# A change to a kernel

A Trainium2 kernel in raw Bass. Each change is traced through the code before it is run; then its result is given, and at the end why.

## The inputs

From the reference program:

~~~python
D_MODEL = 1024
BATCH = 1
SEQ = 1024
DEPTH = 1
RET_HEADS = 4
RET_DK = 128
RET_DV = 256
RET_CHUNK = 128
RET_QK = RET_HEADS * RET_DK
RET_V = RET_HEADS * RET_DV
ROPE_BASE = 10000.0
CONV_WIDTH = 1024
CONV_K = 3
IN_SPLITS = (RET_QK, RET_QK, RET_V, RET_V, CONV_WIDTH, CONV_WIDTH, CONV_WIDTH, D_MODEL, D_MODEL)
IN_WIDTH = 2 * RET_QK + 2 * RET_V + 3 * CONV_WIDTH + 2 * D_MODEL
PEER_HEADS = 8
PEER_NKEYS = 128
PEER_NEXPERTS = PEER_NKEYS * PEER_NKEYS
PEER_QDIM = 256
PEER_HALF = PEER_QDIM // 2
PEER_TOPK = 16
PEER_TOK_BLOCK = 128
PLE_DIM = 256
EPS = 1e-6
kernel_name = "hybrid_retention_shortconv_peer_block"
_drawn_inputs = setup_inputs
def setup_inputs(seed: int = 0) -> dict:
    key = jax.random.key(seed)
    ks = jax.random.split(key, 24)
    f32 = jnp.float32
    nrm = lambda k, shape, scale: jax.random.normal(k, shape, f32) * scale
    return {
        "x": nrm(ks[0], (BATCH, SEQ, D_MODEL), 1.0),
        "p": nrm(ks[1], (DEPTH, BATCH, SEQ, PLE_DIM), 1.0),
        "g_mix": 1.0 + nrm(ks[2], (DEPTH, D_MODEL), 0.01),
        "w_in": nrm(ks[3], (DEPTH, D_MODEL, IN_WIDTH), D_MODEL ** -0.5),
        "conv_w": nrm(ks[4], (DEPTH, CONV_K, CONV_WIDTH), CONV_K ** -0.5),
        "conv_b": nrm(ks[5], (DEPTH, CONV_WIDTH), 0.01),
        "w_ret_up": nrm(ks[6], (DEPTH, RET_V, D_MODEL), RET_V ** -0.5),
        "w_conv_up": nrm(ks[7], (DEPTH, CONV_WIDTH, D_MODEL), CONV_WIDTH ** -0.5),
        "w_out": nrm(ks[8], (DEPTH, D_MODEL, D_MODEL), D_MODEL ** -0.5),
        "g_ffn": 1.0 + nrm(ks[9], (DEPTH, D_MODEL), 0.01),
        "w_peer_q": nrm(ks[10], (DEPTH, D_MODEL, PEER_HEADS * PEER_QDIM), D_MODEL ** -0.5),
        "peer_k1": nrm(ks[11], (DEPTH, PEER_HEADS, PEER_NKEYS, PEER_HALF), PEER_HALF ** -0.5),
        "peer_k2": nrm(ks[12], (DEPTH, PEER_HEADS, PEER_NKEYS, PEER_HALF), PEER_HALF ** -0.5),
        "peer_u": nrm(ks[13], (DEPTH, PEER_NEXPERTS, D_MODEL), D_MODEL ** -0.5),
        "peer_v": nrm(ks[14], (DEPTH, PEER_NEXPERTS, D_MODEL), 0.5),
        "g_ple": 1.0 + nrm(ks[15], (DEPTH, D_MODEL), 0.01),
        "w_ple_proj": nrm(ks[16], (DEPTH, PLE_DIM, D_MODEL), PLE_DIM ** -0.5),
        "w_ple_gate": nrm(ks[17], (DEPTH, D_MODEL, D_MODEL), D_MODEL ** -0.5),
        "g_final": 1.0 + nrm(ks[18], (D_MODEL,), 0.01),
    }
def setup_inputs(seed=0):
    import zlib
    import numpy as np
    out = dict(_drawn_inputs(seed))
    spreads = {}
    factors = {'conv_b': 3.753, 'g_ffn': 2.716, 'g_ple': 8.0, 'g_final': 5.812}
    for name, (base, spread) in spreads.items():
        noise = np.random.default_rng([zlib.crc32(name.encode()), seed]).standard_normal(out[name].shape)
        drawn = base * np.exp(spread * noise) if base else spread * noise
        out[name] = __import__('jax').numpy.asarray(drawn.astype(out[name].dtype))
    for name, factor in factors.items():
        out[name] = (out[name] * factor).astype(out[name].dtype)
    return out
~~~

## The kernel

This version passes the check below. Parts that the changes do not touch are left out, as marked.

~~~python
from contextlib import ExitStack
import numpy as np
import concourse.bass as bass
from concourse import mybir
F32 = mybir.dt.float32
F32R = mybir.dt.float32r
BF16 = mybir.dt.bfloat16
U32 = mybir.dt.uint32
ALU = mybir.AluOpType
ACT = mybir.ActivationFunctionType
AX_X = mybir.AxisListType.X
P = 128
D = 1024
T = 1024
DC = D // P
HALF = 512
HEADS, DK, DV = 4, 128, 256
CHUNK = 128
NCH = T // CHUNK
PH, NKEYS, TOPK = 8, 128, 16
TT = T // P
PLE = 256
EPS = 1e-6
LOWEST = -3.0e38
NE = NKEYS
R_PAIR = 0
M1_PAIR = R_PAIR + 3 * HEADS
C_PAIR = M1_PAIR + DC
M2_PAIR = C_PAIR + 3 * DC // 2
O_PAIR = M2_PAIR + DC
Q_PAIR = O_PAIR + DC // 2
A_PAIR = Q_PAIR + PH
B_PAIR = A_PAIR + NE // 2
P_PAIR = B_PAIR + NE // 2
F_PAIR = P_PAIR + 1
PAIRS = F_PAIR + DC // 2
P_TILE = 2 * B_PAIR
F_TILE = P_TILE + 2
P_MAIN = B_PAIR
F_MAIN = P_MAIN + DC // 2
NS = 2
TS = NS * P
TDN = T - TS
ND = TT - NS
HD = TDN // 2
TB = 32
NBLK = TDN // TB
EG = 4
NGRP = NE // EG
LEAD = 16
SPAN = 18
RINGS = 4
UDOTS = NS * P
DOTS = 2 * UDOTS
FIRST_GATHER = 4
A_DOTS = 2 * (NE - FIRST_GATHER)
B_DOTS = 9
FULL = ((0, 0, HALF), (HALF, HALF, HALF))
DENSE = ((0, TS, HD), (HALF, TS + HD, HD))
FIRST_HEAD = [("kT", 1), ("scores", 0), ("v0", 0), ("v1", 1), ("kv0", 0), ("kv1", 1)]
HEAD = [("o0", 0), ("o1", 1), ("mean", 0), ("kT", 1), ("scores", 0), ("var", 1), ("v0", 0),
        ("v1", 1), ("kv0", 0), ("kv1", 1)]
LAST = [("o0", 0), ("o1", 1), ("mean", 0), ("var", 1)]
class Scratch:
    def __init__(self, uses, filled, before):
        self.uses, self.filled0, self.before = uses, filled, before
    def at(self, name):
        return [n for n, _ in self.uses].index(name)
    def slot(self, name):
        return self.uses[self.at(name)][1]
    def filled(self, name):
        return self.filled0 + self.at(name) + 1
    def free(self, name):
        s = self.slot(name)
        return self.before[s] + sum(1 for _, x in self.uses[:self.at(name)] if x == s) + 1
    def drained(self, name):
        return self.free(name) + 1
def retention_scratch(h):
    if isinstance(h, int) and h == 0:
        return Scratch(FIRST_HEAD, 1, (1, 0))
    uses = LAST if isinstance(h, int) and h == HEADS else HEAD
    return Scratch(uses, 1 + 6 + 10 * (h - 1), (1 + 3 + 5 * (h - 1), 3 + 5 * (h - 1)))
SCRATCH_R = (1 + 3 + 5 * (HEADS - 1) + 2, 3 + 5 * (HEADS - 1) + 2)
FILLED_R = sum(SCRATCH_R)
NORM1 = Scratch([("stat", 0)], FILLED_R, SCRATCH_R)
def query_scratch(h):
    return Scratch([("s0", 1), ("s1", 1)], FILLED_R + 1 + 2 * h, (SCRATCH_R[0] + 1, SCRATCH_R[1] + 1 + 2 * h))
FILLED_Q = FILLED_R + 1 + 2 * PH
NORM2 = Scratch([("stat", 0)], FILLED_Q, (SCRATCH_R[0] + 1, 0))
NORM3 = Scratch([("stat", 0)], FILLED_Q + 1, (SCRATCH_R[0] + 2, 0))
class Steps:
    def __init__(self, eng, sem):
        self.eng, self.sem, self.n, self.k = eng, sem, 0, 0
    def mark(self, ins):
        ins.then_inc(self.sem, 1)
        self.n, self.k = self.n + 1, self.k + 1
    def then(self, ins):
        self.mark(ins)
        self.eng.wait_ge(self.sem, self.n)
    def enter(self, i, per):
        saved = (self.n, self.k)
        self.n, self.k = self.n + i * per, 0
        return saved, per
    def leave(self, entered, turns):
        (n, k), per = entered
        assert self.k == per, (self.k, per)
        self.n, self.k = n + turns * per, k + turns * per
def build(nc, x_t, p_t, stream, u_rows, v_rows, key_t, gains, conv_c, rope, head_c, shape_c, out_t,
          score_d, act_d, gate_d):
    with ExitStack() as ctx:
        def sem(name):
            return ctx.enter_context(nc.semaphore(name))
        def psum(name):
            return ctx.enter_context(nc.psum_tensor(name, [P, 2 * HALF], F32))
        base = (nc.sbuf_base + 31) // 32 * 32
        def region(start):
            at = [start]
            def lay(name, shape, dt):
                t = nc.alloc_sbuf_tensor_at(name, shape, dt, offset=at[0])
                size = int(np.prod(shape[1:])) * (2 if dt == BF16 else 4)
                at[0] += (size + 31) // 32 * 32
                return t
            return lay
        K4 = 4096
        set1 = base
        set2 = set1 + 16 * K4
        res0 = set2 + 16 * K4
        ring0 = res0 + 8 * K4
        tmp0 = ring0 + 6 * K4
        const0 = tmp0 + 5 * K4
        lay = region(const0)
# ... lines 132 to 141 left out
        lay = region(ring0)
# ... lines 143 to 145 left out
        lay = region(set1)
        a_hi = lay("a_hi", [P, DC, T], F32R)
        a_lo = lay("a_lo", [P, DC, T], F32R)
        lay = region(set2)
        mix_hi = lay("mix_hi", [P, DC, T], F32R)
        mix_lo = lay("mix_lo", [P, DC, T], F32R)
        lay = region(res0)
        res = lay("res", [P, DC, T], F32)
        lay = region(tmp0)
        nt0 = lay("nt0", [P, T], F32)
        rowb = lay("rowb", [P, 4, T], F32)
        sqb = rowb[:, 0:2, :]
        nt1 = rowb[:, 2, :]
        nt2 = rowb[:, 3, :]
        lay = region(tmp0)
        sg = lay("sg", [P, T], F32)
        pbuf = lay("pbuf", [P, T + 2], F32)
        z = lay("z", [P, T], F32)
        lay = region(tmp0)
        atok1 = lay("atok1", [P, D], F32)
        rows = [lay(f"rows{b}", [P, D], F32) for b in range(RINGS)]
        lay = region(set2)
        cos = lay("cos", [P, T], F32)
        sin = lay("sin", [P, T], F32)
        kT = lay("kT", [P, T], F32)
        qT = lay("qT", [P, T], F32)
        swapped = lay("swapped", [P, T], F32)
        vrow = lay("vrow", [P, T], F32)
        ktok = lay("ktok", [P, NCH, DK], F32)
        vtok = lay("vtok", [P, NCH, DV], F32)
# ... lines 176 to 181 left out
        lay = region(set1)
# ... lines 183 to 197 left out
        lay = region(set1 + 14 * K4)
# ... lines 199 to 201 left out
        lay = region(set1 + 2 * K4)
# ... lines 203 to 224 left out
        lay = region(set2 + 14 * K4)
        p_raw = lay("p_raw", [P, 2, T], F32)
        lay = region(set1)
# ... lines 228 to 231 left out
        lay = region(set2)
# ... lines 233 to 239 left out
        tile_done = sem("tile_done")
# ... lines 241 to 278 left out
        picked_ready = sem("picked_ready")
        idx_ready = sem("idx_ready")
        sel_filled = sem("sel_filled")
        sel_drained = sem("sel_drained")
        hot_made = sem("hot_made")
        oh_act = sem("oh_act")
        oh_dve = sem("oh_dve")
        gates_filled = sem("gates_filled")
        gates_drained = sem("gates_drained")
        rows_in = [sem(f"rows_in{b}") for b in range(RINGS)]
        dot_done = sem("dot_done")
        s_gelu = sem("s_gelu")
        s_ready = sem("s_ready")
        s_out = sem("s_out")
        s_turned = sem("s_turned")
        s_added = sem("s_added")
        act_st = [sem("act_st0"), sem("act_st1")]
        gate_st = [sem("gate_st0"), sem("gate_st1")]
        p_in = [sem("p_in0"), sem("p_in1")]
# ... lines 298 to 314 left out
        def _(sp):
            def load(pair, s):
                sp.dma_start(raw[:, s, :], stream[bass.ds(2 * pair + s, 1)].rearrange("a p n -> p (a n)")) \
                    .then_inc(raw_in[s], 16)
            for c in range(DC):
                sp.dma_start(res[:, c, :], x_t[c * P:(c + 1) * P, :]).then_inc(x_in[c], 16)
            load(0, 0)
            sp.dma_start(gain[:, :, :], gains).then_inc(consts_in, 16)
# ... lines 323 to 333 left out
            for s in range(2):
                sp.wait_ge(tile_split, 2 * B_PAIR + s - 1)
                load(B_PAIR, s)
            with sp.Fori(1, NE // 2 + 1) as i:
# ... lines 338 to 344 left out
            for c in range(DC):
                sp.wait_ge(out_ready, c + 1)
                sp.dma_start(out_t[c * P:(c + 1) * P, :], res[:, c, :]).then_inc(out_st, 16)
            sp.wait_ge(out_st, 16 * DC)
        @block.gpsimd
        def _(pool):
            def split(pair, s, tile, peeled):
                pool.wait_ge(raw_in[s], 16 * pair + 16)
                if not peeled:
                    pool.wait_ge(tile_done, tile - 1)
                pool.sem_inc(passed_pool, 1)
                pool.tensor_copy(w_hi[:, s, :], raw[:, s, :]).then_inc(hi_made, 1)
                pool.wait_ge(hi_made, tile + 1)
                pool.tensor_tensor(w_lo[:, s, :], raw[:, s, :], w_hi[:, s, :].bitcast(F32), ALU.subtract) \
                    .then_inc(tile_split, 1)
            def odd_rows(norm, first, dst_lo, dst_hi):
                for c in range(1, DC, 2):
                    pool.wait_ge(row_hi, first + c + 1)
                    pool.tensor_tensor(dst_lo[:, c, :], rowb[:, c % 4, :], dst_hi[:, c, :].bitcast(F32),
                                       ALU.subtract).then_inc(norm_lo[1], 1)
# ... lines 365 to 369 left out
                    split(pair, s, 2 * pair + s, False)
            odd_rows(1, 3 * DC, mix_lo, mix_hi)
            with pool.Fori(Q_PAIR + 1, A_PAIR) as pair:
                for s in range(2):
                    split(pair, s, 2 * pair + s, False)
            def gather(k):
                t, n = divmod(k % UDOTS, P)
                if n == 0 and k < UDOTS:
                    pool.wait_ge(idx_ready, t + 1)
                if k >= RINGS:
                    pool.wait_ge(dot_done, k - RINGS + 1)
                table = u_rows if k < UDOTS else v_rows
                pool.indirect_dma_start(rows[k % RINGS][:, :], None, table[:, :],
                                        bass.IndirectOffsetOnAxis(ap=s_idx[:, t, n:n + 1], axis=0)) \
                    .then_inc(rows_in[k % RINGS], 16)
            for e in range(NE):
                split(A_PAIR + e // 2, e % 2, 2 * A_PAIR + e, False)
                if e >= FIRST_GATHER:
                    for i in range(2):
                        gather(2 * (e - FIRST_GATHER) + i)
            k = A_DOTS
            for n in range(NE):
                pool.wait_ge(v_hi_made, n + 1)
                pool.tensor_tensor(v_lo[n // EG % 2][:, n % EG, :], raw[:, n % 2, :],
                                   v_hi[n // EG % 2][:, n % EG, :].bitcast(F32), ALU.subtract).then_inc(v_split, 1)
                if n >= EG:
                    for _ in range(min(3 if n % EG == EG - 1 else 2, DOTS - k)):
                        gather(k)
                        k += 1
            assert k == DOTS
            pool.wait_ge(h_ready, NE)
            for s in range(2):
                split(P_PAIR, s, P_TILE + s, False)
            for s in range(2):
                split(F_PAIR, s, F_TILE + s, False)
            odd_rows(2, 4 * DC + 2, b_lo, b_hi)
            with pool.Fori(1, DC // 2) as i:
                for s in range(2):
                    split(F_PAIR + i, s, F_TILE + 2 * i + s, False)
        @block.tensor
        def _(pe):
            def tile_mm(tile, use, s, rhs_hi, rhs_lo, ready=None, norm=None, amid=None, parts=FULL):
                pe.wait_ge(tile_split, tile + 1)
                pe.wait_ge(main_drained[s], use + 1)
                for c in range(DC):
# ... lines 415 to 420 left out
                    for wt, rows in ((w_hi, rhs_hi), (w_hi, rhs_lo), (w_lo, rhs_hi)):
                        for dst, src, n in parts:
                            last = pe.matmul(main[s][:, dst:dst + n],
# ... lines 424 to 426 left out
                                             stop=(c == DC - 1 and wt is w_lo))
                last.then_inc(tile_done, 1)
            def fill(m, name):
                pe.wait_ge(scr_drained[m.slot(name)], m.free(name))
                return scr[m.slot(name)]
            def column_mean(m, name, ones, rows):
                slot = fill(m, name)
                for half in range(2):
                    last = pe.matmul(slot[:, half * HALF:(half + 1) * HALF], ones[:, :],
                                     rows[:, half * HALF:(half + 1) * HALF], start=True, stop=True)
                last.then_inc(scr_filled, 1)
# ... lines 438 to 447 left out
            def out_part(m, h, e):
                slot = fill(m, f"o{e}")
                for n in range(NCH):
                    dst = slot[:, n * CHUNK:(n + 1) * CHUNK]
                    last = pe.matmul(dst, vtok[:, n, e * P:(e + 1) * P], sdec[:, n, :],
                                     start=True, stop=(n == 0))
                    if n:
                        last = pe.matmul(dst, state[:, n - 1, e * P:(e + 1) * P],
                                         qT[:, n * CHUNK:(n + 1) * CHUNK], start=False, stop=True)
                last.then_inc(scr_filled, 1)
            def to_tokens(m, name, rows):
                slot = fill(m, name)
                for n in range(NCH):
                    last = pe.transpose(slot[:, n * P:(n + 1) * P], rows[:, n * P:(n + 1) * P], ident[:, :])
                last.then_inc(scr_filled, 1)
# ... lines 463 to 511 left out
            def variance():
                pe.wait_ge(ysqsum_ready, HEADS)
                column_mean(m, "var", ones_v, nt2)
# ... lines 515 to 541 left out
            def key_scores(h, s):
                m = query_scratch(h)
                pe.wait_ge(main_drained[s], Q_PAIR + h + 2)
                slot = fill(m, f"s{s}")
                for t in range(TT):
                    last = pe.matmul(slot[:, t * P:(t + 1) * P], qrow[:, s, t * P:(t + 1) * P],
                                     keys[:, bass.ds(2 * h + s, 1), :].rearrange("p a n -> p (a n)"),
                                     start=True, stop=True)
                last.then_inc(scr_filled, 1)
            def queries(h, first=False):
                tile_mm(2 * (Q_PAIR + h), Q_PAIR + h, 0, mix_hi, mix_lo, norm=1 if first else None)
                if not first:
                    key_scores(h - 1, 1)
                tile_mm(2 * (Q_PAIR + h) + 1, Q_PAIR + h, 1, mix_hi, mix_lo)
                key_scores(h, 0)
# ... lines 557 to 576 left out
            def select(j):
                pe.wait_ge(picked_ready, j + 1)
                pe.wait_ge(gates_drained, 32 * j + 2)
                for k in range(3):
                    last = pe.transpose(scr[1][:, k * P:(k + 1) * P], picked[:, k, :], ident[:, :])
                last.then_inc(sel_filled, 1)
            def expert_tile(pair, s):
                tile_mm(2 * pair + s, pair, s, mix_hi, mix_lo, parts=DENSE)
# ... lines 585 to 654 left out
        def _(act):
            def square(i, src, peeled=False):
                if not peeled:
                    act.wait_ge(sq_added, i - 1)
                act.activation(sqb[:, i % 2, :] if isinstance(i, int) else None, src, ACT.Square) \
                    .then_inc(sq_done, 1)
            def rough_rstd(slot, done, count):
                act.activation(nt0[:, :], slot[:, :], ACT.Ln, bias=eps_t[:, 0:1]).then_inc(done, 1)
                act.wait_ge(done, count + 1)
                act.activation(nt0[:, :], nt0[:, :], ACT.Exp, scale=-0.5).then_inc(done, 1)
            def norm_std(m, count):
                act.wait_ge(scr_filled, m.filled("stat"))
                rough_rstd(scr[0], std_done, 2 * count)
            def hi_rows(dst, norm):
                for c in range(DC):
                    act.wait_ge(row_made, norm * DC + c + 1)
                    act.copy(dst[:, c, :], rowb[:, c % 4, :]).then_inc(row_hi, 1)
# ... lines 672 to 685 left out
            def ret_hi(cs):
                for c in cs:
                    act.wait_ge(ret_ready, 2 * (c // 2) + 3)
                    act.copy(mix_hi[:, c, :], res[:, c, :]).then_inc(row_hi, 1)
            def head(h, first=False, last=False):
# ... lines 691 to 720 left out
                if not last:
# ... lines 722 to 731 left out
                    act.copy(vtok[:, :, P:DV], scr[1][:, :].rearrange("p (n k) -> p n k", n=NCH)) \
                        .then_inc(scr_drained[1], 1)
                    act.wait_ge(tile_done, 6 * h + 6)
                    act.activation(g[:, 1, :], main[1][:, :], ACT.Sigmoid).then_inc(sig_ready, 1)
            head(0, first=True)
# ... lines 737 to 740 left out
            with act.Fori(0, DC) as n:
                act.wait_ge(tile_done, 2 * (M1_PAIR + n) + 1)
                act.wait_ge(merged_done, n + 1)
                act.activation(sg[:, :], main[0][:, :], ACT.Sigmoid).then_inc(main_drained[0], 1)
            with act.Fori(0, DC // 2) as i:
                for k in range(2):
                    pair = C_PAIR + 3 * i + (3 * k) // 2
                    s = k
                    act.wait_ge(tile_done, 2 * pair + s + 1)
                    act.wait_ge(merged_done, DC + 2 * i + k + 1)
                    act.copy(sg[:, :], main[s][:, :]).then_inc(main_drained[s], 1)
# ... lines 752 to 754 left out
            with act.Fori(0, DC) as n:
                act.wait_ge(tile_done, 2 * (M2_PAIR + n) + 1)
                act.wait_ge(merged_done, 2 * DC + n + 1)
                act.activation(sg[:, :], main[0][:, :], ACT.Sigmoid).then_inc(main_drained[0], 1)
            for c in range(DC):
                act.wait_ge(merged_done, 2 * DC + c + 2)
                act.copy(a_hi[:, c, :], res[:, c, :]).then_inc(row_hi, 1)
            for c in range(DC):
                act.wait_ge(row_lo, DC + c + 1)
                act.dma_start(res[:, c, :], x_t[c * P:(c + 1) * P, :]).then_inc(x_in[c], 16)
            with act.Fori(0, DC // 2) as i:
                for s in range(2):
                    act.wait_ge(main_drained[s], O_PAIR + i + 2)
                    act.wait_ge(sq_added, DC + 2 * i + s - 1)
                    act.activation(sqb[:, s, :], res[:, bass.ds(2 * i + s, 1), :].rearrange("p a t -> p (a t)"),
                                   ACT.Square).then_inc(sq_done, 1)
            norm_std(NORM1, 1)
            act.dma_start(keys[:, :, :], key_t).then_inc(keys_in, 16)
            hi_rows(mix_hi, 1)
            act.wait_ge(row_turned, DC)
            act.copy(atok1[:, :], scr[1][:, :]).then_inc(scr_drained[1], 1)
            def query(h, s):
                act.wait_ge(tile_done, 2 * (Q_PAIR + h) + s + 1)
                act.copy(qrow[:, s, :], main[s][:, :]).then_inc(main_drained[s], 1)
            def scores_out(h, s):
                m = query_scratch(h)
                act.wait_ge(scr_filled, m.filled(f"s{s}"))
                act.wait_ge(score_st[s], 16 * h + 16)
                act.wait_ge(head_ranked, h + 1)
                act.copy(stage[:, s, :], scr[1][:, :]).then_inc(scr_drained[1], 1)
                act.wait_ge(scr_drained[1], m.drained(f"s{s}"))
                act.dma_start(score_d[:, :, bass.ds(2 * h + s, 1), :].rearrange("t p a n -> p t (a n)"),
                              stage[:, s, TS:T].rearrange("p (t n) -> p t n", t=ND)).then_inc(score_st[s], 16)
# ... lines 788 to 796 left out
            def softmax(n, values):
                act.wait_ge(tops_ready, n + 1)
                act.activation(values[:, :, :], values[:, :, :], ACT.Exp).then_inc(exp_done, 1)
            def load_scores(j):
                act.dma_start(scores[:, :, :], score_d[j].rearrange("p h n -> p h n")).then_inc(score_in, 16)
            for s in range(2):
                act.wait_ge(score_st[s], 16 * PH + 16)
# ... lines 804 to 806 left out
            def gelu(e):
                s = e % 2
                act.wait_ge(tile_done, 2 * A_PAIR + e + 1)
                act.wait_ge(act_st[s], 16 * (e // 2) + 16)
                act.activation(actb[:, s, :].rearrange("p (a t) -> p a t", a=2),
                               main[s][:, :].rearrange("p (a t) -> p a t", a=2)[:, :, 0:HD], ACT.Gelu) \
                    .then_inc(main_drained[s], 1)
                act.wait_ge(main_drained[s], A_PAIR + e // 2 + 2)
                act.dma_start(act_d[e], actb[:, s, :]).then_inc(act_st[s], 16)
            def weigh_hots(m):
                j, q = divmod(m, 16)
                gates = (gate_hi[j % 2][:, :].bitcast(F32), packed[j % 2][:, 2, :])
                for w in range(2):
                    act.wait_ge(hot_made, 2 * m + w + 1)
                    for k in range(4):
                        col = 8 * q + 4 * w + k
                        for lo in range(1 + w):
                            ins = act.activation(mix_lo[:, 4 * w + k, lo * P:(lo + 1) * P],
                                                 mix_hi[:, 4 * w + k, 0:P].bitcast(F32), ACT.Copy,
                                                 scale=gates[lo][:, col:col + 1])
                    ins.then_inc(oh_act, 1)
            def gates_out(m):
                block = m // 4
# ... lines 830 to 842 left out
            def sparse_gelu(t):
                act.wait_ge(dot_done, P * (t + 1))
                if t + 1 < NS:
                    act.copy(scr[0][:, :], atok1[:, :]).then_inc(atok_in, 1)
                act.activation(s_dot[:, t, :], s_dot[:, t, :], ACT.Gelu).then_inc(s_gelu, 1)
            def load_act(b, k):
                u = b % 2
                act.dma_start(h32[u][:, k, :], act_d[EG * b + k]).then_inc(act_in[k], 16)
            def load_gates(b, dst):
                act.dma_start(dst[:, :, :, :].rearrange("p b e t -> p b (e t)"),
                              gate_d[:, :, EG * b:EG * (b + 1), :].rearrange("b p e t -> p b (e t)")) \
                    .then_inc(gate_ins, 16)
            def v_cast(n):
                b, k = divmod(n, EG)
                act.wait_ge(raw_in[n % 2], 16 * (B_PAIR + n // 2) + 16)
                act.copy(v_hi[b % 2][:, k, :], raw[:, n % 2, :]).then_inc(v_hi_made, 1)
            def h_cast(b, k):
                act.wait_ge(h32_ready, EG * b + k + 1)
                act.copy(h_hi[b % 2][:, k, :], h32[b % 2][:, k, :]).then_inc(hhi_ready, 1)
            half_way = FIRST_GATHER + P // 2 - 1
            for e in range(NE):
                gelu(e)
                j, k = divmod(e - LEAD, SPAN)
                if e == half_way:
                    sparse_gelu(0)
                if e == LEAD - 1:
                    softmax(NS, sel_v[0])
                    load_scores(1)
                if 0 <= j < ND:
# ... lines 872 to 879 left out
                if e == NE - 5:
                    for k in range(EG):
                        load_act(0, k)
                if e == NE - 4:
                    for q in gate_st:
                        act.wait_ge(q, 16 + 16 * (NBLK // 2))
                    load_gates(0, gate_first)
                if e == NE - 2:
                    v_cast(0)
            for k in range(EG):
                h_cast(0, k)
            act.wait_ge(tile_done, 2 * B_PAIR)
            load_gates(1, gate_in)
            for k in range(EG):
                load_act(1, k)
            v_cast(1)
            v_cast(2)
            v_cast(3)
            for b in range(NGRP - 1):
                act.wait_ge(b_filled, DC * b + 8)
                if b == 1:
                    sparse_gelu(1)
                if b:
                    for k in range(EG):
                        load_act(b + 1, k)
                for k in range(EG):
                    v_cast(EG * (b + 1) + k)
                    h_cast(b + 1, k)
                if b + 2 < NGRP:
                    load_gates(b + 2, gate_in)
            for t in range(NS):
                act.wait_ge(dot_done, UDOTS + P * (t + 1))
            act.wait_ge(dot_done, DOTS)
            for t in range(NS):
                act.copy(rows[t][:, :], scr[t][:, :]).then_inc(s_out, 1)
            for c in range(2):
                act.dma_start(p_raw[:, c, :], p_t[c * P:(c + 1) * P, :]).then_inc(p_in[c], 16)
# ... lines 917 to 920 left out
            def ple_out(n):
                s = n % 2
                if n % 4 == 3:
                    act.wait_ge(tile_done, P_TILE + n // 4 + 1)
                else:
                    act.wait_ge(ple_filled, n - n // 4 + 1)
                act.copy(ple[:, n, :], main[s][:, :]).then_inc(main_drained[s], 1)
# ... lines 928 to 952 left out
        def _(dve):
            steps = Steps(dve, dve_step)
            def add_square(i, first, s):
                dve.wait_ge(sq_done, i + 1)
                if first:
                    dve.tensor_copy(nt2[:, :], sqb[:, s, :]).then_inc(sq_added, 1)
                else:
                    dve.wait_ge(sq_added, i)
                    dve.tensor_tensor(nt2[:, :], nt2[:, :], sqb[:, s, :], ALU.add).then_inc(sq_added, 1)
            def newton(slot, rough, rough_done, drained, value):
                dve.wait_ge(rough, rough_done - 1)
                dve.tensor_scalar(nt1[:, :], slot[:, :], -0.5, -0.5 * EPS, ALU.mult, ALU.add).then_inc(drained, 1)
                dve.wait_ge(rough, rough_done)
                steps.then(dve.tensor_tensor(nt2[:, :], nt0[:, :], nt0[:, :], ALU.mult))
                dve.wait_ge(drained, value)
                steps.then(dve.tensor_tensor(nt2[:, :], nt2[:, :], nt1[:, :], ALU.mult))
                steps.then(dve.scalar_tensor_tensor(nt0[:, :], nt2[:, :], 1.5, nt0[:, :], ALU.add, ALU.mult))
            def norm_rstd(m, count):
                newton(scr[0], std_done, 2 * count + 2, scr_drained[0], m.drained("stat"))
            def norm_rows(norm, first, which, dst_lo, dst_hi):
                def row(c):
                    if c >= 4:
                        dve.wait_ge(norm_lo[c % 2], 4 * norm + c // 2 - 1)
                        if norm == 1:
                            dve.wait_ge(row_turned, c - 3)
                    dve.scalar_tensor_tensor(rowb[:, c % 4, :], res[:, c, :], gain[:, which, c:c + 1], nt0[:, :],
                                             ALU.mult, ALU.mult).then_inc(row_made, 1)
# ... lines 980 to 1005 left out
            def rotary(dst, s):
                steps.mark(dve.tensor_tensor(dst[:, :], main[s][:, :], cos[:, :], ALU.mult))
                steps.mark(dve.tensor_copy(swapped[0:64, :], main[s][64:128, :]))
                dve.tensor_copy(swapped[64:128, :], main[s][0:64, :]).then_inc(main_drained[s], 1)
            def rotary_end(dst):
                steps.then(dve.tensor_tensor(swapped[:, :], swapped[:, :], sin[:, :], ALU.mult))
                dve.tensor_tensor(dst[:, :], dst[:, :], swapped[:, :], ALU.add).then_inc(kq_ready, 1)
            def lo_of(first, dst_lo, dst_hi, src, cs=range(DC)):
                for c in cs:
                    dve.wait_ge(row_hi, first + c + 1)
                    dve.tensor_tensor(dst_lo[:, c, :], src[:, c, :], dst_hi[:, c, :].bitcast(F32), ALU.subtract) \
                        .then_inc(row_lo, 1)
# ... lines 1018 to 1111 left out
                    def c_of(q):
                        return convc[:, bass.ds(j, 1), q:q + 1].rearrange("p a q -> p (a q)")
# ... lines 1114 to 1134 left out
            def merge(n):
                r = res[:, bass.ds(n, 1), :].rearrange("p a t -> p (a t)")
                dve.wait_ge(main_drained[0], M2_PAIR + n + 2)
                dve.wait_ge(tile_done, 2 * (M2_PAIR + n) + 2)
                dve.tensor_tensor(sg[:, :], main[1][:, :], sg[:, :], ALU.mult).then_inc(main_drained[1], 1)
                dve.wait_ge(main_drained[1], M2_PAIR + n + 2)
                steps.then(dve.tensor_tensor(r, r, sg[:, :], ALU.add))
                dve.sem_inc(merged_done, 1)
# ... lines 1143 to 1167 left out
            def settled():
                dve.wait_ge(dve_step, steps.n)
            def rank_top(src, x):
                for s in range(2):
                    steps.mark(dve.max(v16[x][:, s, 0:8], src[s]))
            def rank_first(src, x, index):
                for s in range(2):
                    steps.mark(dve.max_index(index(s, 0), v16[x][:, s, 0:8], src[s]))
                    steps.mark(dve.match_replace(left[x][:, s, :], v16[x][:, s, 0:8], src[s], LOWEST))
            def rank_next(x):
                for s in range(2):
                    steps.mark(dve.max(v16[x][:, s, 8:16], left[x][:, s, :]))
            def rank_pairs(x, index):
                for s in range(2):
                    steps.mark(dve.max_index(index(s, 8), v16[x][:, s, 8:16], left[x][:, s, :]))
                steps.mark(dve.tensor_tensor(cand[x][:, :, :],
                                             v16[x][:, 0, :].unsqueeze(2).to_broadcast([P, TOPK, TOPK]),
                                             v16[x][:, 1, :].unsqueeze(1).to_broadcast([P, TOPK, TOPK]), ALU.add))
            def flat(x):
                return cand[x][:, :, :].rearrange("p a b -> p (a b)")
            def best_top(x, value):
                steps.mark(dve.max(value(0), flat(x)))
            def best_first(x, index, value):
                steps.mark(dve.max_index(index(2, 0), value(0), flat(x)))
                steps.mark(dve.match_replace(candl[x][:, :], value(0), flat(x), LOWEST))
            def best_next(x, value):
                steps.mark(dve.max(value(8), candl[x][:, :]))
            def best_last(x, index, value):
                steps.mark(dve.max_index(index(2, 8), value(8), candl[x][:, :]))
            def pick_begin(x):
                steps.then(dve.tensor_copy(gsum[:, :], sel_v[x][:, :, 0:1].rearrange("p h a -> p (h a)")))
                steps.then(dve.tensor_tensor(sel_v[x][:, :, :], sel_v[x][:, :, :],
                                             gsum[:, :].unsqueeze(2).to_broadcast([P, PH, TOPK]), ALU.subtract))
                dve.sem_inc(tops_ready, 1)
                pos = sel_ix[x][:, :, 2 * TOPK:3 * TOPK]
                steps.mark(dve.tensor_scalar(pos_a[:, :, :], pos, 4, None, ALU.logical_shift_right))
                steps.mark(dve.tensor_scalar(pos_b[:, :, :], pos, TOPK - 1, None, ALU.bitwise_and))
# ... lines 1205 to 1221 left out
            def pick_end(n, x):
                dve.wait_ge(exp_done, n + 1)
                steps.then(dve.tensor_reduce(gsum[:, :], sel_v[x][:, :, :], AX_X, ALU.add))
                steps.then(dve.reciprocal(gsum[:, :], gsum[:, :]))
                steps.then(dve.tensor_tensor(picked[:, 2, :].rearrange("p (h k) -> p h k", h=PH), sel_v[x][:, :, :],
                                             gsum[:, :].unsqueeze(2).to_broadcast([P, PH, TOPK]), ALU.mult))
            def nothing():
                pass
# ... lines 1230 to 1232 left out
                def q_index(x):
                    return lambda a, at: sel_ix[x][:, h, a * TOPK + at:a * TOPK + at + 8]
                def q_value(x):
                    return lambda at: sel_v[x][:, h, at:at + 8]
# ... lines 1237 to 1272 left out
                steps.then(dve.tensor_copy(s_gate[:, t, :], picked[:, 2, :]))
            at_dot = [0]
            def dot(left_to_do=1):
                for _ in range(left_to_do):
                    k = at_dot[0]
                    at_dot[0] += 1
                    if k >= DOTS:
                        return
                    t, n = divmod(k % UDOTS, P)
                    got = rows[k % RINGS]
                    if k < UDOTS and n == 0 and t:
                        dve.wait_ge(atok_in, t)
                    if k >= UDOTS and n == 0:
                        dve.wait_ge(s_ready, t + 1)
                        dve.wait_ge(dot_done, k)
                    dve.wait_ge(rows_in[k % RINGS], 16 * (k // RINGS) + 16)
                    if k < UDOTS:
                        dve.tensor_tensor_reduce(got[:, :], got[:, :], scr[0][:, :], 1.0, 0.0, ALU.mult, ALU.add,
                                                 s_dot[:, t, n:n + 1]).then_inc(dot_done, 1)
                    elif n == 0:
                        dve.tensor_scalar(scr[t][:, :], got[:, :], s_dot[:, t, 0:1], None, ALU.mult) \
                            .then_inc(dot_done, 1)
                    else:
                        dve.wait_ge(dot_done, k)
                        dve.scalar_tensor_tensor(scr[t][:, :], got[:, :], s_dot[:, t, n:n + 1], scr[t][:, :],
                                                 ALU.mult, ALU.add).then_inc(dot_done, 1)
            def weigh_sparse(t):
                dve.wait_ge(s_gelu, t + 1)
                steps.then(dve.tensor_tensor(s_dot[:, t, :], s_dot[:, t, :], s_gate[:, t, :], ALU.mult))
                dve.sem_inc(s_ready, 1)
            def rank(h, stops):
                x = 0
                src = (scores[:, 2 * h, :], scores[:, 2 * h + 1, :])
                def index(a, at):
                    return sel_ix[x][:, h, a * TOPK + at:a * TOPK + at + 8]
                def value(at):
                    return sel_v[x][:, h, at:at + 8]
                settled()
                rank_top(src, x)
                dot(stops[0])
                settled()
                rank_first(src, x, index)
                settled()
                rank_next(x)
                dot(stops[1])
                settled()
                rank_pairs(x, index)
                settled()
                best_top(x, value)
                dot(stops[2])
                settled()
                best_first(x, index, value)
                settled()
                best_next(x, value)
                dot(stops[3])
                settled()
                best_last(x, index, value)
            def hots(m, w):
                j, q = divmod(m, 16)
                at = packed[j % 2]
                cols = slice(8 * q + 4 * w, 8 * q + 4 * w + 4)
                dve.wait_ge(gates_filled, 2 * m + w + 1)
                dve.tensor_tensor(mix_hi[:, 4 * w:4 * w + 4, 0:2 * P].rearrange("p t (a n) -> p a t n", a=2),
                                  iota[:, :].unsqueeze(1).unsqueeze(1).to_broadcast([P, 2, 4, NKEYS]),
                                  at[:, 0:2, cols].unsqueeze(3).to_broadcast([P, 2, 4, NKEYS]),
                                  ALU.is_equal).then_inc(hot_made, 1)
                if w == 0:
                    dve.wait_ge(hot_made, 2 * m + 1)
                    dve.tensor_tensor(mix_lo[:, 0:4, P:2 * P], mix_hi[:, 0:4, 0:P].bitcast(F32),
                                      at[:, 2, cols].unsqueeze(2).to_broadcast([P, 4, NKEYS]),
                                      ALU.mult).then_inc(oh_dve, 1)
            def unpack(j):
                at = packed[j % 2]
                dve.wait_ge(sel_filled, j + 1)
                if j >= 2:
                    dve.wait_ge(oh_act, 32 * (j - 1))
                steps.mark(dve.tensor_copy(at[:, 0:2, :].rearrange("p a t -> p (a t)"), scr[1][:, 0:2 * P]))
                steps.then(dve.tensor_copy(gate_hi[j % 2][:, :], scr[1][:, 2 * P:3 * P]))
                steps.then(dve.tensor_tensor(at[:, 2, :], scr[1][:, 2 * P:3 * P],
                                             gate_hi[j % 2][:, :].bitcast(F32), ALU.subtract))
                dve.sem_inc(sel_drained, 1)
            def pick(n, x):
                def one():
                    dot(1)
                pick_begin(x)
                pick_key(x, 0, one)
                pick_key(x, 1, one)
                pick_end(n, x)
                dve.sem_inc(picked_ready, 1)
            dve.wait_ge(tile_done, 2 * A_PAIR)
            for j in range(ND + 1):
                if j < ND:
                    dve.wait_ge(score_in, 16 * j + 16)
                for h in range(PH):
                    if j:
                        if h == 0:
                            unpack(j - 1)
                        for w in range(2):
                            hots(16 * (j - 1) + 2 * h, w)
                    if j < ND:
                        rank(h, (1, 1, 1, int(j > 0)))
                    else:
                        dot(4)
                    if j:
                        for w in range(2):
                            hots(16 * (j - 1) + 2 * h + 1, w)
                if at_dot[0] > P and at_dot[0] <= P + SPAN * 2:
                    weigh_sparse(0)
                if j < ND:
                    settled()
                    pick(NS + j, 0)
                else:
                    dot(4)
            dot(A_DOTS - at_dot[0])
            def weigh(b, k):
                u = b % 2
                gates = gate_in if b else gate_first
                if k == 0:
                    dve.wait_ge(gate_ins, 16 * b + 16)
                dve.wait_ge(act_in[k], 16 * b + 16)
                h3 = h32[u][:, k, :].rearrange("p (b t) -> p b t", t=TB)
                dve.tensor_tensor(h3, h3, gates[:, :, k, :], ALU.mult).then_inc(h32_ready, 1)
            def lo_of_group(b, k):
                u = b % 2
                dve.wait_ge(hhi_ready, EG * b + k + 1)
                dve.tensor_tensor(h_lo[u][:, k, :], h32[u][:, k, :], h_hi[u][:, k, :].bitcast(F32), ALU.subtract) \
                    .then_inc(h_ready, 1)
            def drain(b, dt):
                r = res[:, dt, TS:T].rearrange("p (a t) -> p a t", a=2)
                dve.wait_ge(b_filled, DC * b + dt + 1 + 8)
                dve.tensor_tensor(r, main[dt % 2][:, :].rearrange("p (a t) -> p a t", a=2)[:, :, 0:HD], r, ALU.add) \
                    .then_inc(b_drained, 1)
            for k in range(EG):
                weigh(0, k)
            for k in range(EG):
                lo_of_group(0, k)
            for b in range(NGRP - 1):
                for dt in range(DC):
                    if dt < 2:
                        weigh(b + 1, 2 * dt)
                        weigh(b + 1, 2 * dt + 1)
                    elif dt < 6:
                        lo_of_group(b + 1, dt - 2)
                    if b == 2 and dt == 0:
                        weigh_sparse(1)
                    dot(2 if dt == DC - 1 else 1)
                    drain(b, dt)
            dve.wait_ge(s_turned, NS)
            for t in range(NS):
                r = res[:, :, t * P:(t + 1) * P]
                dve.tensor_tensor(r, scr[t][:, :].rearrange("p (c t) -> p c t", c=DC), r, ALU.add).then_inc(s_added, 1)
            for c in range(2):
                dve.wait_ge(row_hi, 4 * DC + c + 1)
                dve.tensor_tensor(p_lo[:, c, :], p_raw[:, c, :], p_hi[:, c, :].bitcast(F32), ALU.subtract) \
                    .then_inc(row_lo, 1)
            for dt in range(DC):
# ... lines 1429 to 1451 left out
def weight_tiles(w):
    k, n = w.shape
    return w.reshape(k // P, P, n // P, P).transpose(2, 1, 0, 3).reshape(n // P, P, k)
# ... lines 1455 to 1474 left out
def kernel(x, p, g_mix, w_in, conv_w, conv_b, w_ret_up, w_conv_up, w_out, g_ffn, w_peer_q, peer_k1,
# ... lines 1476 to 1478 left out
    def a(v):
        return np.asarray(v)
    w_in_t = weight_tiles(a(w_in)[0])
    at = np.cumsum([0, 4, 4, 8, 8, 8, 8, 8, 8, 8])
# ... lines 1483 to 1510 left out
        "rope": rope, "head_c": head_c, "shape_c": shape_c,
    }
    arrays = {k: np.ascontiguousarray(v) for k, v in arrays.items()}
    nc = bacc.Bacc("TRN2", target_bir_lowering=False, num_devices=1)
    ins = [nc.dram_tensor(k, v.shape, F32, kind="ExternalInput").ap() for k, v in arrays.items()]
    out_t = nc.dram_tensor("out_t", (D, T), F32, kind="ExternalOutput").ap()
    score_d = nc.dram_tensor("score_d", (ND, P, 2 * PH, NKEYS), F32, kind="Internal").ap()
    act_d = nc.dram_tensor("act_d", (NE, P, TDN), F32, kind="Internal").ap()
    gate_d = nc.dram_tensor("gate_d", (NBLK, P, NKEYS, TB), F32, kind="Internal").ap()
    build(nc, *ins, out_t, score_d, act_d, gate_d)
    r = run_bass_kernel_spmd(nc, [arrays], core_ids=[0])
    return np.ascontiguousarray(r.results[0]["out_t"].T)[None]
~~~

## The check

Each version is built for the chip and then run in the instruction-level simulator with its race detector on. The run must end, and the outputs must be finite and agree with the reference within bounds. A version can fail by a data race, a semaphore race, a deadlock, NaN or inf, wrong values, a read of memory that it has not written, or a refusal by the build. The simulator fills memory that was never written with NaN and refuses most reads of bytes that still belong to an earlier tile. The race detector takes semaphore waits and drains, with what follows from them, as order. Queue order serves between TensorE's matmuls and transposes, except in the row-tile case below; on another engine it does not order a compute instruction's write after an earlier compute instruction's read, whatever the distance. It also counts as data races, when nothing orders them, two engines on one PSUM bank and 32-partition quadrant, reads included; two matmuls from different row tiles of one tiling mode into one bank and quadrant; and two Pool instructions in which different Q7 cores both read or both write the same 16 partitions, the cores being counted from each operand's start partition. A wait on an engine's compute instruction covers its earlier compute instructions. Most reads of SBUF or PSUM bytes last written under another tensor's name are refused, padding included.

## Change 1, to the kernel above

~~~diff
--- before.py
+++ after.py
@@ -1,3 +1,4 @@
+import collections
 from contextlib import ExitStack
 import numpy as np
 import concourse.bass as bass
@@ -49,12 +50,24 @@
 NGRP = NE // EG
 LEAD = 16
 SPAN = 18
-RINGS = 4
 UDOTS = NS * P
 DOTS = 2 * UDOTS
 FIRST_GATHER = 4
-A_DOTS = 2 * (NE - FIRST_GATHER)
-B_DOTS = 9
+A_DOTS = 2 * (NE - 2 * FIRST_GATHER)
+FIRST_DOTS = 2
+def row_homes():
+    homes, before, turn, last, used = [], [], [], {}, collections.Counter()
+    for k in range(DOTS):
+        home = k % 12 if k < A_DOTS else k % 9
+        if k < A_DOTS and home >= 4:
+            home += 5
+        homes.append(home)
+        before.append(last.get(home))
+        used[home] += 1
+        turn.append(used[home])
+        last[home] = k
+    return homes, before, turn
+HOMES, BEFORE, TURN = row_homes()
 FULL = ((0, 0, HALF), (HALF, HALF, HALF))
 DENSE = ((0, TS, HD), (HALF, TS + HD, HD))
 FIRST_HEAD = [("kT", 1), ("scores", 0), ("v0", 0), ("v1", 1), ("kv0", 0), ("kv1", 1)]
@@ -106,7 +119,7 @@
         assert self.k == per, (self.k, per)
         self.n, self.k = n + turns * per, k + turns * per
 def build(nc, x_t, p_t, stream, u_rows, v_rows, key_t, gains, conv_c, rope, head_c, shape_c, out_t,
-          score_d, act_d, gate_d):
+          score_d, act_d, gate_d, res_d):
     with ExitStack() as ctx:
         def sem(name):
             return ctx.enter_context(nc.semaphore(name))
@@ -163,7 +176,12 @@
         z = lay("z", [P, T], F32)
         lay = region(tmp0)
         atok1 = lay("atok1", [P, D], F32)
-        rows = [lay(f"rows{b}", [P, D], F32) for b in range(RINGS)]
+        rows = [lay(f"rows{b}", [P, D], F32) for b in range(4)]
+        rows.append(nc.alloc_sbuf_tensor_at("rows4", [P, D], F32, offset=tmp0))
+        for i, at in enumerate((ring0 + 5 * K4, set1 + 14 * K4, set2 + 14 * K4, set2 + 15 * K4)):
+            rows.append(nc.alloc_sbuf_tensor_at(f"rows{5 + i}", [P, D], F32, offset=at))
+        for i in range(DC):
+            rows.append(nc.alloc_sbuf_tensor_at(f"rows{9 + i}", [P, D], F32, offset=res0 + i * K4))
         lay = region(set2)
         cos = lay("cos", [P, T], F32)
         sin = lay("sin", [P, T], F32)
@@ -285,7 +303,9 @@
         oh_dve = sem("oh_dve")
         gates_filled = sem("gates_filled")
         gates_drained = sem("gates_drained")
-        rows_in = [sem(f"rows_in{b}") for b in range(RINGS)]
+        rows_in = [sem(f"rows_in{b}") for b in range(9 + DC)]
+        res_st = sem("res_st")
+        res_in = [sem(f"res_in{c}") for c in range(DC)]
         dot_done = sem("dot_done")
         s_gelu = sem("s_gelu")
         s_ready = sem("s_ready")
@@ -376,18 +396,24 @@
                 t, n = divmod(k % UDOTS, P)
                 if n == 0 and k < UDOTS:
                     pool.wait_ge(idx_ready, t + 1)
-                if k >= RINGS:
-                    pool.wait_ge(dot_done, k - RINGS + 1)
+                if k == 4:
+                    pool.wait_ge(res_st, 16 * DC)
+                if k == A_DOTS:
+                    for q in act_st:
+                        pool.wait_ge(q, 16 + 16 * (NE // 2))
+                if BEFORE[k] is not None:
+                    pool.wait_ge(dot_done, BEFORE[k] + 1)
                 table = u_rows if k < UDOTS else v_rows
-                pool.indirect_dma_start(rows[k % RINGS][:, :], None, table[:, :],
+                pool.indirect_dma_start(rows[HOMES[k]][:, :], None, table[:, :],
                                         bass.IndirectOffsetOnAxis(ap=s_idx[:, t, n:n + 1], axis=0)) \
-                    .then_inc(rows_in[k % RINGS], 16)
+                    .then_inc(rows_in[HOMES[k]], 16)
             for e in range(NE):
                 split(A_PAIR + e // 2, e % 2, 2 * A_PAIR + e, False)
-                if e >= FIRST_GATHER:
+                if FIRST_GATHER <= e < NE - FIRST_GATHER:
                     for i in range(2):
                         gather(2 * (e - FIRST_GATHER) + i)
             k = A_DOTS
+            pool.wait_ge(tile_done, 2 * B_PAIR)
             for n in range(NE):
                 pool.wait_ge(v_hi_made, n + 1)
                 pool.tensor_tensor(v_lo[n // EG % 2][:, n % EG, :], raw[:, n % 2, :],
@@ -398,6 +424,7 @@
                         k += 1
             assert k == DOTS
             pool.wait_ge(h_ready, NE)
+            pool.wait_ge(dot_done, DOTS)
             for s in range(2):
                 split(P_PAIR, s, P_TILE + s, False)
             for s in range(2):
@@ -773,6 +800,8 @@
             hi_rows(mix_hi, 1)
             act.wait_ge(row_turned, DC)
             act.copy(atok1[:, :], scr[1][:, :]).then_inc(scr_drained[1], 1)
+            for c in range(DC):
+                act.dma_start(res_d[c], res[:, c, :]).then_inc(res_st, 16)
             def query(h, s):
                 act.wait_ge(tile_done, 2 * (Q_PAIR + h) + s + 1)
                 act.copy(qrow[:, s, :], main[s][:, :]).then_inc(main_drained[s], 1)
@@ -859,7 +888,7 @@
             def h_cast(b, k):
                 act.wait_ge(h32_ready, EG * b + k + 1)
                 act.copy(h_hi[b % 2][:, k, :], h32[b % 2][:, k, :]).then_inc(hhi_ready, 1)
-            half_way = FIRST_GATHER + P // 2 - 1
+            half_way = LEAD + 2 * SPAN + 16
             for e in range(NE):
                 gelu(e)
                 j, k = divmod(e - LEAD, SPAN)
@@ -886,6 +915,9 @@
                     load_gates(0, gate_first)
                 if e == NE - 2:
                     v_cast(0)
+                    act.wait_ge(dot_done, A_DOTS)
+                    for c in range(DC):
+                        act.dma_start(res[:, c, :], res_d[c]).then_inc(res_in[c], 16)
             for k in range(EG):
                 h_cast(0, k)
             act.wait_ge(tile_done, 2 * B_PAIR)
@@ -1279,13 +1311,13 @@
                     if k >= DOTS:
                         return
                     t, n = divmod(k % UDOTS, P)
-                    got = rows[k % RINGS]
+                    got = rows[HOMES[k]]
                     if k < UDOTS and n == 0 and t:
                         dve.wait_ge(atok_in, t)
                     if k >= UDOTS and n == 0:
                         dve.wait_ge(s_ready, t + 1)
                         dve.wait_ge(dot_done, k)
-                    dve.wait_ge(rows_in[k % RINGS], 16 * (k // RINGS) + 16)
+                    dve.wait_ge(rows_in[HOMES[k]], 16 * TURN[k])
                     if k < UDOTS:
                         dve.tensor_tensor_reduce(got[:, :], got[:, :], scr[0][:, :], 1.0, 0.0, ALU.mult, ALU.add,
                                                  s_dot[:, t, n:n + 1]).then_inc(dot_done, 1)
@@ -1370,13 +1402,13 @@
                         for w in range(2):
                             hots(16 * (j - 1) + 2 * h, w)
                     if j < ND:
-                        rank(h, (1, 1, 1, int(j > 0)))
+                        rank(h, (1, 1, 1, 1) if j else (0,) + 3 * (int(h >= FIRST_DOTS),))
                     else:
                         dot(4)
                     if j:
                         for w in range(2):
                             hots(16 * (j - 1) + 2 * h + 1, w)
-                if at_dot[0] > P and at_dot[0] <= P + SPAN * 2:
+                if j == 4:
                     weigh_sparse(0)
                 if j < ND:
                     settled()
@@ -1399,6 +1431,8 @@
                     .then_inc(h_ready, 1)
             def drain(b, dt):
                 r = res[:, dt, TS:T].rearrange("p (a t) -> p a t", a=2)
+                if b == 0:
+                    dve.wait_ge(res_in[dt], 16)
                 dve.wait_ge(b_filled, DC * b + dt + 1 + 8)
                 dve.tensor_tensor(r, main[dt % 2][:, :].rearrange("p (a t) -> p a t", a=2)[:, :, 0:HD], r, ALU.add) \
                     .then_inc(b_drained, 1)
@@ -1408,15 +1442,15 @@
                 lo_of_group(0, k)
             for b in range(NGRP - 1):
                 for dt in range(DC):
-                    if dt < 2:
-                        weigh(b + 1, 2 * dt)
-                        weigh(b + 1, 2 * dt + 1)
-                    elif dt < 6:
-                        lo_of_group(b + 1, dt - 2)
+                    drain(b, dt)
+                    if dt < EG:
+                        weigh(b + 1, dt)
+                    else:
+                        lo_of_group(b + 1, dt - EG)
                     if b == 2 and dt == 0:
                         weigh_sparse(1)
                     dot(2 if dt == DC - 1 else 1)
-                    drain(b, dt)
+            dot(DOTS - at_dot[0])
             dve.wait_ge(s_turned, NS)
             for t in range(NS):
                 r = res[:, :, t * P:(t + 1) * P]
@@ -1517,6 +1551,7 @@
     score_d = nc.dram_tensor("score_d", (ND, P, 2 * PH, NKEYS), F32, kind="Internal").ap()
     act_d = nc.dram_tensor("act_d", (NE, P, TDN), F32, kind="Internal").ap()
     gate_d = nc.dram_tensor("gate_d", (NBLK, P, NKEYS, TB), F32, kind="Internal").ap()
-    build(nc, *ins, out_t, score_d, act_d, gate_d)
+    res_d = nc.dram_tensor("res_d", (DC, P, T), F32, kind="Internal").ap()
+    build(nc, *ins, out_t, score_d, act_d, gate_d, res_d)
     r = run_bass_kernel_spmd(nc, [arrays], core_ids=[0])
     return np.ascontiguousarray(r.results[0]["out_t"].T)[None]
~~~

### Trace

1. Hunks in order.
 - Constants: RINGS and B_DOTS go. A_DOTS becomes 2*(128-8)=240 (was 248). HOMES/BEFORE/TURN are built.
 - `build` gains `res_d`.
 - `rows` grows to 17: rows4 on atok1, rows5 at ring0+5*K4, rows6 at set1+14*K4, rows7/8 at set2+14/15*K4, rows9..16 on res.
 - Semaphores: 17 `rows_in`, `res_st`, `res_in[c]`.
 - Pool gather: new waits and homes, A gathers only for e in 4..123, waits on tile_done 2*B_PAIR and dot_done DOTS.
 - ACT: res saved to res_d, half_way 67 to 68, res reloaded at e=126.
 - DVE: dot homes, rank stops, weigh_sparse(0) at j==4, drain waits res_in, B loop reordered, trailing dots.
 - Host: res_d is declared.

2. Homes. For k<240, k%12 gives 0..3 and 9..16. For k>=240, k%9 gives 0..8. First A trip: k=4 is home 9, the first one on res, and `if k == 4: pool.wait_ge(res_st, 16 * DC)` covers all eight saves (128). Middle: k=12 is home 0 with BEFORE 0, so it waits for dot_done 1. Switch: k=243 is home 0, BEFORE 228, so it waits for 229. The wait `16 * TURN[k]` counts uses per home, and a home has one gather in flight at a time. Closed.

3. Does rows4 overwrite atok1 while ACT reads it? Home 4 is first used at k=247, after gather 243 waited for dot_done 229. Dot 128 waited `atok_in` 1, so the copy out of atok1 is complete. Closed.

4. rows5..8. The pool waits tile_done 2*B_PAIR and, at k=240, both `act_st` at 16+16*64. p_raw is loaded after ACT's `act.wait_ge(dot_done, DOTS)`; the split of P_PAIR follows the pool's own DOTS wait. The layouts at ring0, set1+14*K4 and in the B phase are in omitted lines, so full disjointness is not decided here.

5. res and res_d. The save follows row_turned DC, so the norm rows have been read. The reload follows `act.wait_ge(dot_done, A_DOTS)`; dot 4 depends on a gather issued after res_st reached 128, so the res_d read is ordered after its writes. The drain waits res_in[dt] at b=0, which also covers the later s_added. The Trainium skill's DMA page says that queue placement does not order DMAs and a full semaphore count does; these chains use full counts. Closed.

6. A phase pace. The old totals (24 rank dots at j=0, 32 per later j, the window 128<at_dot<=164, 248 at the end) fit 4 dots per pick; pick_key is partly omitted. New: 18+4=22 after j=0, then 58, 94, and 126 before the pick of j=3. Can ACT's wait for 128 at e=68 hang? There j,k = 2,16, so sixteen steps of that block are past. Dots 126 and 127 would come in pick_key, before `exp_done` is waited for, and gather 127 is issued at e=67 with BEFORE 115. No cycle shows in the printed lines. The final `dot(A_DOTS - at_dot[0])` takes the count from 238 to 240.

7. B phase gather numbers. The pool issues 2,2,2,3 gathers in each group from n=4, until all DOTS are issued:
 - n=4..7 issue k=240..248.
 - n=8 starts at k=249; n=8..11 issue 249..257.
 Each n first waits `v_hi_made` n+1, which ACT's v_cast(n) makes.

8. ACT in the B phase. Before its loop it casts v 0..3 and loads acts for groups 0 and 1. Trip b=0 casts v 4..7, h_casts group 1 and calls `load_gates(2, gate_in)`. Trip b=1 waits b_filled 16 and then, before anything else, runs `if b == 1: sparse_gelu(1)`, whose first line is `act.wait_ge(dot_done, P * (t + 1))`, that is 256. Only afterwards come `load_act(2, k)` and v_cast(8..11).

9. Can dot_done reach 256 there? That needs dots through k=255. Gathers 249..255 are issued at n=8 and later, behind v_hi_made 9, which only v_cast(8) makes. v_cast(8) stands behind the 256 wait on ACT's own stream. With all work of DVE trip b=0 done, dots 240..248 are complete and dot_done is 249. Seven are missing.

10. Does DVE have another way on? In trip b=1 it runs drain(1,0), then weigh(2,0), which waits `act_in[0]` at 16*2+16=48. Only load_act(0,0) and load_act(1,0) have been issued, giving 32; the third is in ACT's trip b=1 after sparse_gelu. DVE stops there too. Even past it, dot 249 would wait for a gather never issued.

11. Check against the old constants: A_DOTS was 248, and nine dots in b=0 gave 257, at least 256, so ACT's wait at b==1 could be met. The new total is 249, and the diff moves neither sparse_gelu(1) nor the `b == 1` test. A different hidden number of pick dots cannot help, since the pool issues only 240 gathers in the A phase and nine more before n=8.

12. The rest of the B order. In trip b=0, drain(0,0) comes first, then weigh(1,0) on acts already loaded. Dot 240 needs v_cast(4), which precedes h_cast(1,0). The lo steps at dt 4..7 need h_casts fed by weighs at dt 0..3. Trip 0 passes; the stop is in trip 1. `dot(DOTS - at_dot[0])` is never reached.

13. Weighing. The cycle is ACT waiting dot_done 256, DVE waiting act_in[0] 48, and the pool waiting v_hi_made 9, each behind ACT's trip b=1. It follows from fixed counts and holds on every schedule. The undecided layouts of rows5..8 are only possible faults. The forecast is a hang early in the value phase.

Verdict before the run: it deadlocks (chance of passing: 3 in 100).

### Result

The version deadlocked.

~~~text
DeadlockException: Deadlock detected!
simulate(): machine quiescent with 54 timeline(s) still parked — deadlock:
  core 0 I-11414: parked on SemWait { wait: SyncWait { sync_type: semaphore, id: 189, ant_name: Some("dot_done"), wait_mode: sem_ge_imm, wait_value: Some(256), wait_reg: None }, receive_overhead_ns: 8 }
  core 0 I-15767: parked on SemWait { wait: SyncWait { sync_type: semaphore, id: 204, ant_name: Some("act_in0"), wait_mode: sem_ge_imm, wait_value: Some(48), wait_reg: None }, receive_overhead_ns: 7 }
[cut]
~~~

## Trying a fix

Steps 8 to 11 found it: ACT's `dot_done` 256 and DVE's `act_in0` 48 are the printed waits; the rest is cut. The repair can let trip b=1 feed dots 249 to 255 before ACT asks for 256, by putting `sparse_gelu(1)` in trip 2.

~~~diff
--- before.py
+++ after.py
@@ -930,5 +930,5 @@
             for b in range(NGRP - 1):
                 act.wait_ge(b_filled, DC * b + 8)
-                if b == 1:
+                if b == 2:
                     sparse_gelu(1)
                 if b:
~~~

ACT's trip 1 now loads acts and casts v 8..11, the pool issues gathers 249 to 257, and DVE's trip 1 lifts `dot_done` to 258, past 256. `weigh_sparse(1)` at b=2 still follows: ACT runs the gelu before loading what `weigh(3, 0)` awaits. Dot 384 comes much later. The last dots, 510 and 511, fall in trip 30. The remaining risk is a hidden overlap of rows5 to rows8 with left-out layouts. Chance of passing: 77 in 100.

The patched version passed the check.

The pass confirms that a later `sparse_gelu(1)` removes the cycle, and shows no second fault behind it; the patched version was not run on a chip. The patch cures the fault and keeps the change whole. It gives up only one group of lead between that gelu and `weigh_sparse(1)`, which stays in trip b=2. The forecast's doubt about rows5 to rows8 rested on left-out layouts; no fault appeared there.

## Why change 1 failed

The code decides it: a wait can be met only by increments that do not depend, directly or through other engines, on what lies behind it. Before the change, the larger `A_DOTS` of 248 plus nine dots in trip b=0 protected the ACT line. The Trainium skill's page on debugging hangs lists unsatisfiable semaphore waits as a cause, so a chip would hang on the failing version as well (not run).

The trace in hindsight. Steps 8 and 9 decided it, with step 10 naming the second parked wait; the numbers of these three hold. Step 11's old count also holds: 248 + 9 = 257. Step 6 rested on the partly omitted `pick_key`; the first result settles it, since ACT got past the wait for 128. The possible overlap of rows5 to rows8 in step 4 rested on left-out layouts. The hang did not settle it, but the patched version leaves those placements alone and passed the check.

To carry over. When work items are moved from one phase to a later one, recount every fixed-threshold wait on their progress counter, and check that the remaining items it counts can be issued and completed without anything placed behind that wait on its own engine.
